# A change to a kernel

A Trainium2 kernel in raw Bass. Each change is traced through the code before it is run; then its result is given, and at the end why.

## The inputs

From the reference program:

~~~python
D_MODEL = 1024
BATCH = 1
SEQ = 512
DEPTH = 2
GRID_W = 64
CTX_LEN = 256
HEAD_DIM = 64
D_MIX = D_MODEL
A_HEADS = D_MIX // (2 * HEAD_DIM)
A_DIM = A_HEADS * HEAD_DIM
B_Q_HEADS = D_MIX // (2 * HEAD_DIM)
B_KV_HEADS = max(1, B_Q_HEADS // 4)
B_Q_DIM = B_Q_HEADS * HEAD_DIM
B_KV_DIM = B_KV_HEADS * HEAD_DIM
C_HEADS = D_MIX // HEAD_DIM
C_DIM = C_HEADS * HEAD_DIM
EVEN_SPLITS = (3 * A_DIM, A_DIM, A_HEADS, A_HEADS, A_HEADS, A_HEADS, B_Q_DIM, B_KV_DIM, B_KV_DIM)
IN_EVEN = sum(EVEN_SPLITS)
IN_ODD = 3 * C_DIM
SHORT_CONV = 3
DELTA_CHUNK = 64
Q_BLOCK = 128
NA_ROWS_MAX = 8
NA_COLS = 16
ROPE_THETA = 10000.0
N_EXPERTS = 16
EXPERT_FF = D_MODEL
EC_CAPACITY = 2
N_EVEN = (DEPTH + 1) // 2
N_ODD = DEPTH // 2
EPS = 1e-6
F32 = jnp.float32
kernel_name = 'hybrid_deltanet_gqa_natten_ecmoe_dit'
~~~

The reference program's inputs, by name, type and shape:

~~~text
x: float32 [1, 512, 1024]
c: float32 [1, 1024]
ctx: float32 [1, 256, 1024]
c_ctx: float32 [1024]
ada_w: float32 [2, 1024, 6144]
ada_b: float32 [2, 6144]
ln1_g: float32 [2, 1024]
ln2_g: float32 [2, 1024]
even_w_in: float32 [1, 1024, 2848]
even_conv_w: float32 [1, 3, 1536]
even_a_log: float32 [1, 2, 8]
even_dt_bias: float32 [1, 2, 8]
even_out_norm_g: float32 [1, 64]
even_q_norm_g: float32 [1, 64]
even_k_norm_g: float32 [1, 64]
even_w_out: float32 [1, 1024, 1024]
odd_w_in: float32 [1, 1024, 3072]
odd_rpb: float32 [1, 16, 15, 31]
odd_w_out: float32 [1, 1024, 1024]
router_w: float32 [2, 1024, 16]
expert_w_gate: float32 [2, 16, 1024, 1024]
expert_w_up: float32 [2, 16, 1024, 1024]
expert_w_down: float32 [2, 16, 1024, 1024]
final_norm_g: float32 [1024]
~~~

## The kernel

This version passes the check below. Parts that the changes do not touch are left out, as marked.

~~~python
from contextlib import ExitStack
import numpy as np
import concourse.bass as bass
from concourse import mybir
from concourse.alu_op_type import AluOpType as ALU
ACT = mybir.ActivationFunctionType
AX = mybir.AxisListType.X
F32 = mybir.dt.float32
P = 128
D = 1024
KT = D // P
CTX, LAT = 256, 512
TOK = CTX + LAT
CT, LT = CTX // P, LAT // P
NT = CT + LT
HD = 64
AH = 8
OH = 16
NE = 16
CAP_L, CAP_C = 2 * LAT // NE, 2 * CTX // NE
EPS = 1e-6
RING = 8
PADL = 64
AW = CTX + 2 * PADL + LAT
LO = CTX + PADL
# ... lines 26 to 44 left out
    sel = np.zeros((P, 8, P), np.float32)
# ... lines 46 to 103 left out
def bc(ap, shape):
    return ap.broadcast_to(shape)
def build(nc, t, out):
    ctx = ExitStack()
    with ctx:
# ... lines 109 to 112 left out
        ps = ctx.enter_context(nc.psum_tensor("ps", [P, 8, 512], F32))
        hs = sb("h", NT * D)
        H = hs[:, :].rearrange("p (t d) -> p t d", t=NT)
        ring_t = sb("ring", RING * D)
        ring = ring_t[:, :].rearrange("p (u n) -> p u n", u=RING)
        base_t = sb("base", 321)
        IDENT, ONES, SLOT, PIDX = base_t[:, 0:P], base_t[:, P:2 * P], base_t[:, 256:320], base_t[:, 320:321]
        gate_t = sb("gates", 4 * D)
        GATE = gate_t[:, :].rearrange("p (w v n) -> p w v n", w=2, v=2)
        modT_t = sb("modT", 2 * 6 * KT)
        modT = modT_t[:, :].rearrange("p (v i k) -> p v i k", v=2, i=6)
# ... lines 124 to 128 left out
        AT = scale_t[:, :].rearrange("p (w v k) -> p w v k", w=2, v=2)
        stat_t = sb("stats", 32)
        eps_t = sb("eps", 2)
        EPSC, ONE = eps_t[:, 0:1], eps_t[:, 1:2]
        WORK = 52900 - NT * D - RING * D - 321 - 4 * D - 96 - 256 - 32 - 32 - 32 - 2 - 1536
        rows_sb = sb("modrows", 3 * 512)
        work = sb("work", WORK)
        def region(first, words, pattern=None, **kw):
            assert first + words <= WORK, (first, words, WORK)
            ap = work[:, first:first + words]
# ... lines 139 to 146 stand in the diff
        stream = []
        def add(kind, *args):
            stream.append((kind, args))
            return len(stream) - 1
        def landed(pe, u):
            pe.wait_ge(w_land[u % RING], 16 * (u // RING + 1))
            return ring[:, u % RING, :]
# ... lines 154 to 159 left out
        ada1_in = sem("ada1_in")
# ... lines 161 to 167 left out
        ROWS = rows_t[:, :].rearrange("p (r n) -> p r n", r=3)
        SEL = region(25000, 8 * P, "p (s m) -> p s m", s=8)
# ... lines 170 to 186 left out
        def ada_finish_pe(pe, l):
            pe.wait_ge(rows_ok, 3 * LB(l) + 2)
            for r in range(2):
                for m in range(4):
                    tr = pe.transpose(ps[:, 3 + r, m * P:(m + 1) * P], ROWS[:, r, m * P:(m + 1) * P], IDENT)
# ... lines 192 to 213 left out
        def ada_finish_dve(dve, l, step):
            dve.wait_ge(modT_mm, 1 * LB(l) + 1)
            for r in range(2):
                for m in range(4):
                    for a in range(2):
                        src = ps[:, 3 + r, m * P:(m + 1) * P].rearrange("p (g b v) -> p g b v", g=2, b=2)
# ... lines 220 to 230 left out
        NORMS = ["n1_0", "n2_0", "n1_1", "n2_1"]
# ... lines 232 to 294 left out
        A = region(0, KT * AW, "p (k t) -> p k t", k=KT)
        XN = region(7168, NT * D, "p (t d) -> p t d", t=NT)
        JUNK = region(13312, 2 * D, "p (b d) -> p b d", b=2)
        QKB = region(7168, NT * 640, "p (t n) -> p t n", t=NT)
        VB = region(11008, NT * P, "p (t n) -> p t n", t=NT)
# ... lines 300 to 313 left out
        PT = region(24648, 2 * TOK, "p (b n) -> p b n", b=2)
# ... lines 315 to 349 left out
        gq_s, gq_max, gq_exp, gq_tr, gq_pta, gq_ptd, gq_pv, gq_o, gq_rinv = (sem(n) for n in (
            "gq_s", "gq_max", "gq_exp", "gq_tr", "gq_pta", "gq_ptd", "gq_pv", "gq_o", "gq_rinv"))
# ... lines 352 to 485 left out
        def btrans_pe(pe):
            for tt in range(NT):
# ... lines 488 to 494 left out
                for c in range(5):
                    tr = pe.transpose(ps[:, b + c // 4, c % 4 * P:(c % 4 + 1) * P], QKB[:, tt, c * P:(c + 1) * P], IDENT)
# ... lines 497 to 503 left out
        def btrans_act(act):
            act.wait_ge(qtp_zero, 1)
            for tt in range(NT):
# ... lines 507 to 509 left out
                nc.scalar.copy(KTB[:, tt * P:(tt + 1) * P], ps[:, 2 * (tt % 2) + 1, 0:P]).then_inc(bqt_act, 1)
        ITEMS = 8 * NT
        def keys(n):
            return CTX if n // 8 < CT else TOK
        def gqa_pe(pe):
            pe.wait_ge(bqt_dve, NT)
            pe.wait_ge(bqt_act, NT)
            def scores(n):
                if n >= 2:
                    pe.wait_ge(gq_exp, n - 1)
                b, q = 2 * (n % 2), QTP[:, n % 8, n // 8 * P:(n // 8 + 1) * P]
                mm = pe.matmul(ps[:, b, 0:min(512, keys(n))], q, KTB[:, 0:min(512, keys(n))], start=True, stop=True)
# ... lines 522 to 527 stand in the diff
                    scores(n + 1)
                pe.wait_ge(gq_exp, n + 1)
                if n >= 1:
                    pe.wait_ge(gq_pta, n)
                    pe.wait_ge(gq_ptd, n)
                nk = keys(n) // P
                for c in range(nk):
                    bank, col = (4 + c // 4, c % 4 * P) if nk > 2 else (4 + c, 0)
                    tr = pe.transpose(ps[:, bank, col:col + P], PB[:, n % 2, c * P:(c + 1) * P], IDENT)
                tr.then_inc(gq_tr, 1)
                if n % 16 == 0 and n >= 16:
                    pe.wait_ge(rows_ok, 3 + n // 16)
                if n == 0:
# ... lines 541 to 555 stand in the diff
                if n >= 2:
                    dve.wait_ge(gq_pv, n - 1)
                m = 512 if keys(n) > CTX else P
                nc.vector.tensor_copy(PT[:, n % 2, 0:m], ps[:, 4, 0:m]).then_inc(gq_ptd, 1)
            def tile_out(tt):
                dve.wait_ge(gq_exp, 8 * tt + 8)
                nc.vector.reciprocal(RINV[:, 8 * tt:8 * tt + 8], RSUM[:, 8 * tt:8 * tt + 8]).then_inc(gq_rinv, 1)
                dve.wait_ge(gq_rinv, tt + 1)
                dve.wait_ge(gq_pv, 8 * tt + 8)
                nc.vector.tensor_tensor(
                    YC[:, tt, 512:1024].rearrange("p (e s d) -> p s e d", e=2, d=HD),
                    ps[:, 6, :].rearrange("p (s e d) -> p s e d", e=2, d=HD),
                    bc(RINV[:, 8 * tt:8 * tt + 8].rearrange("p (s e) -> p s e", e=2).unsqueeze(3), [P, 4, 2, HD]),
                    ALU.mult).then_inc(gq_o, 1)
            for n in range(ITEMS + 1):
                if n < ITEMS:
# ... lines 572 to 574 left out
                    nc.vector.tensor_reduce(NEGM[:, n % 2:n % 2 + 1],
                                            ps[:, 2 * (n % 2):2 * (n % 2) + 2, :].rearrange("p b n -> p (b n)")[:, 0:keys(n)],
# ... lines 577 to 586 stand in the diff
                    act.wait_ge(gq_max, n + 1)
                    if n >= 2:
                        act.wait_ge(gq_tr, n - 1)
                    nc.scalar.activation(PB[:, n % 2, 0:keys(n)],
                                         ps[:, 2 * (n % 2):2 * (n % 2) + 2, :].rearrange("p b n -> p (b n)")[:, 0:keys(n)],
                                         ACT.Exp, bias=NEGM[:, n % 2:n % 2 + 1],
                                         accum_out=RSUM[:, n:n + 1]).then_inc(gq_exp, 1)
                if n >= 1:
                    m = n - 1
                    act.wait_ge(gq_tr, m + 1)
                    if m >= 2:
                        act.wait_ge(gq_pv, m - 1)
                    if keys(m) > CTX:
                        nc.scalar.copy(PT[:, m % 2, 512:768], ps[:, 5, 0:256]).then_inc(gq_pta, 1)
                    else:
                        nc.scalar.copy(PT[:, m % 2, P:2 * P], ps[:, 5, 0:P]).then_inc(gq_pta, 1)
        XS = region(16200, 2 * XW, "p (b n) -> p b n", b=2)
        CV = region(16200 + 2 * XW, 2 * XW, "p (b n) -> p b n", b=2)
        CC = region(7168, 3 * TOK, "p (b n) -> p b n", b=3)
        QKVT = region(20900, NT * 3 * 512, "p (t n) -> p t n", t=NT)
        cv_zero, cv_x, cv_c, cv_s, cv_tr, cv_outd, cv_outa, cv_xc = (sem(n) for n in (
            "cv_zero", "cv_x", "cv_c", "cv_s", "cv_tr", "cv_outd", "cv_outa", "cv_step"))
        def conv_pe(pe):
            def back(c):
# ... lines 611 to 615 left out
                for tt in range(NT):
                    bank, col = (b, (tt - CT) * P) if tt >= CT else (b + 1, tt * P)
                    tr = pe.transpose(ps[:, bank, col:col + P], CC[:, c % 3, tt * P:(tt + 1) * P], IDENT)
# ... lines 619 to 685 left out
        VLO = region(7168, 1024, "p (m n) -> p m n", m=32)
        NB = region(8192, 1024, "p (c r) -> p c r", c=32)
        T64 = region(8192, 1024, "p (t h n) -> p t h n", t=2, h=8)
        WB = region(9216, 1024, "p (i c) -> p i c", i=32)
        VUP = region(10240, 1024, "p (m n) -> p m n", m=32)
# ... lines 691 to 694 left out
        S = region(30504, 1024, "p (d q n) -> p d q n", d=2, q=4)
        DO = heads(31528, HD)
        ATB = region(0, 2048, "p (b h n) -> p b h n", b=2, h=8)
        RR, VN = heads(2048, HD), heads(2560, HD)
# ... lines 699 to 1131 left out
        og_sq, og_ss, og_rt, og_ok, yt_tr, yt_ok, yt_oka, h_back, op_mm, op_ok, op_x = (sem(n) for n in (
            "og_sq", "og_ss", "og_rt", "og_ok", "yt_tr", "yt_ok", "yt_oka", "h_back", "op_mm", "op_ok", "op_x"))
# ... lines 1134 to 1159 left out
        def yt_pe(pe):
            pe.wait_ge(og_ok, NT)
            for k in range(KT):
# ... lines 1163 to 1165 left out
                for tt in range(NT):
                    bank, col = (2 * (k % 2) + 1, tt * P) if tt < CT else (2 * (k % 2), (tt - CT) * P)
                    tr = pe.transpose(ps[:, bank, col:col + P], YC[:, tt, k * P:(k + 1) * P], IDENT)
# ... lines 1169 to 1178 left out
        def outproj_pe(pe, u0, tiles, ycols, mm_sem, ok_sem, base=0):
            for j in range(2 * len(tiles)):
                tt, half = tiles[j // 2], j % 2
# ... lines 1182 to 1192 left out
        def outproj_dve(dve, u0, tiles, mm_sem, prod_sem, ok_sem, w, PROD, base=0):
            n = 2 * len(tiles)
            for j in range(n + 1):
                if j < n:
                    tt, half = tiles[j // 2], j % 2
                    if j < n - 1:
                        dve.wait_ge(mm_sem, max(base - 1, 0) + j + 1)
                    else:
                        dve.wait_ge(w_free, u0 + KT)
                    v = 1 if tt < CT else 0
                    nc.vector.tensor_tensor(PROD[:, j % 4, :], ps[:, 4 + j % 4, :], GATE[:, w, v, half * 512:half * 512 + 512],
                                            ALU.mult).then_inc(ok_sem, 1)
                if j >= 1:
                    tt, half = tiles[(j - 1) // 2], (j - 1) % 2
                    dve.wait_ge(ok_sem, base + j)
                    hh = H[:, tt, half * 512:half * 512 + 512]
                    nc.vector.tensor_tensor(hh, hh, PROD[:, (j - 1) % 4, :], ALU.add).then_inc(prod_sem, 1)
        XM = region(0, NT * D, "p (t d) -> p t d", t=NT)
# ... lines 1211 to 1238 stand in the diff
            return range(NT) if l == 0 else range(CT, NT)
        def pick_pe(pe, l):
            n = NORMS[2 * l + 1]
            pe.wait_ge(mo["wr"], 16 * (l + 1))
# ... lines 1243 to 1250 left out
            mm.then_inc(mo["lg"], 1)
            pe.wait_ge(mo["aff"], l + 1)
            for tt in tiles_of(l):
                if tt < CT:
                    tr = pe.transpose(ps[0:C0 + NE, 6, tt * P:(tt + 1) * P], AFFC[:, tt, :], IDENT)
                else:
                    tr = pe.transpose(ps[0:NE, 5, (tt - CT) * P:(tt - CT + 1) * P], AFF[:, tt, :], IDENT)
            tr.then_inc(mo["aft"], 1)
            pe.wait_ge(mo["sid"], 2 * l + 2)
            n = C0 + NE if l == 0 else NE
            pe.transpose(ps[:, 4, 0:n], PICKF[0:n, :], IDENT[0:n, 0:n])
            pe.transpose(ps[:, 5, 0:n], TOPS[0:n, :], IDENT[0:n, 0:n]).then_inc(mo["sidt"], 1)
        def pick_act(act, l):
            t0 = tiles_of(l)[0]
            act.wait_ge(mo["sm_sub"], l + 1)
# ... lines 1266 to 1274 stand in the diff
            last.then_inc(mo["ste"], 1)
        def pick_dve(dve, l, step):
            t0, n = tiles_of(l)[0], len(tiles_of(l))
            rows = C0 + NE if l == 0 else NE
            dve.wait_ge(mo["lg"], l + 1)
# ... lines 1280 to 1294 left out
            nc.vector.tensor_tensor(AFF[:, CT:, :], LG[:, CT:, :], bc(MX[:, 2, CT:NT].unsqueeze(2), [P, LT, NE]),
                                    ALU.mult).then_inc(mo["aff"], 1)
            dve.wait_ge(mo["aft"], l + 1)
            if l == 0:
                nc.vector.tensor_copy(ROWS0[C0:C0 + NE, 0:CTX], ps[C0:C0 + NE, 6, 0:CTX])
            step(nc.vector.tensor_copy(ROWS0[0:NE, :], ps[0:NE, 5, 0:LAT]))
            for r in range(CAP_L // 8):
                some = slice(0, rows if r < CAP_C // 8 else NE)
                row, top, pick = ROWS0[some, :], TOPS[some, 8 * r:8 * r + 8], PICKU[some, 8 * r:8 * r + 8]
                step(nc.vector.max(top, row))
                last = nc.vector.max_index(pick, top, row)
                if r + 1 < CAP_L // 8:
# ... lines 1307 to 1496 stand in the diff
                    for k in range(KT):
                        for e in range(2):
                            j = u0 + 16 * m + 2 * k + e
                            sp.wait_ge(w_free, j - RING + 1 + p * 48)
                            src = t[name][l].rearrange("(q e) r n -> q e r n", e=2)
                            src = src[bass.ds(p, 1), e, k * P:(k + 1) * P, :].rearrange("q r n -> (q r) n")
                            sp.dma_start(ring[:, j % RING, :], src).then_inc(w_land[j % RING], 16)
        U_MOE = [len(stream), 0]
# ... lines 1505 to 1508 left out
        for kind in ("oq", "ok", "wv", "wout1"):
            for c in range(KT):
                add(kind, c)
        U_MOE[1] = len(stream) + OFF
        AO = region(0, KT * AW, "p (k t) -> p k t", k=KT)
        QO = region(7168, OH * LAT, "p (h t) -> p h t", h=OH)
# ... lines 1515 to 1519 left out
        OP = region(4096, 2 * 512, "p (b n) -> p b n", b=2)
        OPT = region(5120, 2 * 512, "p (b n) -> p b n", b=2)
        OPROD = region(0, 4 * 512, "p (b n) -> p b n", b=4)
        OB = region(29696, 2 * 512, "p (b n) -> p b n", b=2)
# ... lines 1524 to 1526 left out
        YO = QO
# ... lines 1528 to 1615 left out
            def values(n):
                j, h, g = n // OH, n % OH, n // 8
                pe.wait_ge(gq_pta, GB0 + n + 1)
                if n % 8 == 0 and g >= 2:
                    pe.wait_ge(gq_o, GO0 + g - 1)
                for c in range(4):
                    m = c if c < 2 else CT + j + c - 2
                    mm = pe.matmul(ps[:, 5 + g % 2, n % 8 * HD:(n % 8 + 1) * HD], OPT[:, n % 2, c * P:(c + 1) * P],
                                   VO[:, m, h * HD:(h + 1) * HD], start=(c == 0), stop=(c == 3))
                mm.then_inc(gq_pv, 1)
# ... lines 1626 to 1643 left out
        def oatt_dve(dve, step):
# ... lines 1645 to 1654 left out
            def turned(g):
                dve.wait_ge(o_yt, g + 1)
                j, half = g // 2, g % 2
                nc.vector.tensor_copy(YO[:, 4 * half:4 * half + 4, j * P:(j + 1) * P],
                                      ps[:, 7, :].rearrange("p (k n) -> p k n", k=4)).then_inc(o_yc, 1)
# ... lines 1660 to 1676 left out
        def rows_dve(dve):
            dve.wait_ge(o_yc, OITEMS // 8)
            for i in range(LT):
                src = YO[:, 0:KT, :].rearrange("p k (c r) -> p k r c", r=8)[:, :, 2 * i:2 * i + 2, :]
# ... lines 1681 to 1708 left out
        def odd_dve(dve, step):
# ... lines 1710 to 1717 left out
            outproj_dve(dve, U_OUT1, list(range(CT, NT)), op_mm, op_x, op_ok, 0, OPROD, OP0)
            dve.wait_ge(op_x, OP0 + 2 * LT)
        def odd_act(act):
            ada_finish_act(act, 1)
            norm_act(act, "n1_1", range(NT), OJUNK, True, 0, AO,
                     lambda act, i: act.wait_ge(mp["back"], 32))
# ... lines 1724 to 1731 stand in the diff
                if q >= 4:
                    pool.wait_ge(gq_max, GB0 + 4 * (q - 4) + 4)
                j = q // 4
                kind = (0, 1, 1, 2)[j]
                pool.dma_start(BIAS[:, q % 4], t["bias"][kind, :, 4 * (q % 4):4 * (q % 4) + 4, :]).then_inc(o_bias[q % 4], 16)
        FIN = region(0, LT * D, "p (t d) -> p t d", t=LT)
        def final_act(act):
            act.wait_ge(mp["back"], 48)
            for i in range(LT):
                if i >= 2:
                    act.wait_ge(sq_ok, 3 * NT + LT + i - 1)
# ... lines 1743 to 1755 left out
        def stream_units(sp, lo, hi, off):
            for u in range(lo, hi):
                kind, args = stream[u]
# ... lines 1759 to 1809 left out
        def _(pe):
# ... lines 1811 to 1827 left out
            pe.wait_ge(gq_exp, ITEMS)
            pe.wait_ge(gq_o, NT)
# ... lines 1830 to 1833 left out
            pe.wait_ge(yt_ok, KT)
            pe.wait_ge(yt_oka, KT)
# ... lines 1836 to 1846 stand in the diff
            nc.vector.memset(EPSC, EPS)
            nc.vector.memset(ONE, 1.0).then_inc(dve_eps, 1)
            nc.vector.memset(A[:, :, CTX:LO], 0.0)
            nc.vector.memset(A[:, :, LO + LAT:AW], 0.0)
# ... lines 1851 to 1864 left out
            dve.wait_ge(h_back, 32)
            outproj_dve(dve, U_OUT0, list(range(NT)), op_mm, op_x, op_ok, 0, PROD)
# ... lines 1867 to 1877 stand in the diff
            act.wait_ge(small_in, 32)
            act.wait_ge(sT_zero, 1)
            nc.scalar.activation(sT[:, :, 0:2], cT.rearrange("p (k v) -> p k v", v=2), ACT.Silu).then_inc(s_silu, 1)
# ... lines 1881 to 1893 left out
            gated_act(act)
            yt_act(act)
# ... lines 1896 to 1907 stand in the diff
            nc.gpsimd.memset(sT_t[:, :], 0.0).then_inc(sT_zero, 1)
            pool.wait_ge(am_ok, KT)
# ... lines 1910 to 1913 left out
            pool.dma_start(rows_t[:, :], t["adab"][1]).then_inc(ada1_in, 16)
# ... lines 1915 to 1918 left out
            pool.dma_start(H[:, 0:CT, :], t["ctx"].rearrange("(t p) d -> p t d", p=P)).then_inc(h_back, 16)
            pool.dma_start(H[:, CT:NT, :], t["x"].rearrange("(t p) d -> p t d", p=P)).then_inc(h_back, 16)
# ... lines 1921 to 1932 stand in the diff
    arrays = lay_out({name: np.asarray(value) for name, value in inputs.items()})
    nc = _bacc.Bacc("TRN2", target_bir_lowering=False, num_devices=1)
    t = {name: nc.dram_tensor(name, list(value.shape), F32, kind="ExternalInput").ap() for name, value in arrays.items()}
    out = nc.dram_tensor("out", [LAT, D], F32, kind="ExternalOutput").ap()
    build(nc, t, out)
    result = _run(nc, [arrays], core_ids=[0])
    return result.results[0]["out"].reshape(1, LAT, D)
~~~

## The check

Each version is built for the chip and then run in the instruction-level simulator with its race detector on. The run must end, and the outputs must be finite and agree with the reference within bounds. A version can fail by a data race, a semaphore race, a deadlock, NaN or inf, wrong values, a read of memory that it has not written, or a refusal by the build. The simulator fills memory that was never written with NaN and refuses most reads of bytes that still belong to an earlier tile.

## Change 1, to the kernel above

~~~diff
--- before.py
+++ after.py
@@ -139,8 +139,7 @@
             return ap.rearrange(pattern, **kw) if pattern else ap
         gb_rows = nc.dram_tensor("gb_rows", [32, TOK], F32, kind="Internal").ap()
         xm_rows = nc.dram_tensor("xm_rows", [TOK, D], F32, kind="Internal").ap()
-        hl_rows = nc.dram_tensor("hl_rows", [LAT, D], F32, kind="Internal").ap()
-        hc_rows = nc.dram_tensor("hc_rows", [CTX, D], F32, kind="Internal").ap()
+        h_rows = nc.dram_tensor("h_rows", [TOK, D], F32, kind="Internal").ap()
         attn_rows = nc.dram_tensor("attn_rows", [2 * NT, P, AH * P], F32, kind="Internal").ap()
         w_land = [sem(f"w_land{s}") for s in range(RING)]
         w_free = sem("w_free")
@@ -522,6 +521,16 @@
                 if keys(n) > 512:
                     mm = pe.matmul(ps[:, b + 1, 0:keys(n) - 512], q, KTB[:, 512:keys(n)], start=True, stop=True)
                 mm.then_inc(gq_s, 1)
+            def values(n):
+                nk, kv = keys(n) // P, n % 2
+                pe.wait_ge(gq_pta, n + 1)
+                pe.wait_ge(gq_ptd, n + 1)
+                if n % 8 == 0 and n >= 8:
+                    pe.wait_ge(gq_o, n // 8)
+                for c in range(nk):
+                    mm = pe.matmul(ps[:, 6, n % 8 * HD:(n % 8 + 1) * HD], PT[:, n % 2, c * P:(c + 1) * P],
+                                   VB[:, c, kv * HD:(kv + 1) * HD], start=(c == 0), stop=(c == nk - 1))
+                mm.then_inc(gq_pv, 1)
             scores(0)
             for n in range(ITEMS):
                 if n + 1 < ITEMS:
@@ -541,15 +550,9 @@
                     pe.wait_ge(g_act, 1)
                     pe.wait_ge(g_rowT, 1)
                 ada_matmuls(pe, 1, n, 7)
-                pe.wait_ge(gq_pta, n + 1)
-                pe.wait_ge(gq_ptd, n + 1)
-                if n % 8 == 0 and n >= 8:
-                    pe.wait_ge(gq_o, n // 8)
-                kv = n % 2
-                for c in range(nk):
-                    mm = pe.matmul(ps[:, 6, n % 8 * HD:(n % 8 + 1) * HD], PT[:, n % 2, c * P:(c + 1) * P],
-                                   VB[:, c, kv * HD:(kv + 1) * HD], start=(c == 0), stop=(c == nk - 1))
-                mm.then_inc(gq_pv, 1)
+                if n >= 1:
+                    values(n - 1)
+            values(ITEMS - 1)
         def gqa_dve(dve, step):
             def copy_p(n):
                 dve.wait_ge(gq_tr, n + 1)
@@ -577,10 +580,11 @@
                                             AX, ALU.max, negate=True).then_inc(gq_max, 1)
                 if n >= 1:
                     copy_p(n - 1)
-                if n >= 1 and n % 8 == 0:
+                if n >= 9 and n % 8 == 1:
                     tile_out(n // 8 - 1)
                 if n >= 1 and n % 16 == 0:
                     ada_rows_dve(dve, 1, n // 16 - 1, 7)
+            tile_out(NT - 1)
         def gqa_act(act):
             for n in range(ITEMS + 1):
                 if n < ITEMS:
@@ -1211,28 +1215,35 @@
         AM = region(6144, KT * AW, "p (k t) -> p k t", k=KT)
         MJ = region(13312, 2 * D, "p (b d) -> p b d", b=2)
         XP = region(6144, 1024, "p (k s) -> p k s", k=KT)
-        XSC = region(7168, 512, "p (k s) -> p k s", k=KT)
-        HID, HIDC = region(7680, D), region(8704, D)
+        HID = region(7680, D)
         HT = region(9728, 1024, "p (k s) -> p k s", k=KT)
-        HTC = region(10752, 512, "p (k s) -> p k s", k=KT)
-        SIL, SILC = region(26624, D), region(27648, D)
+        SIL = region(26624, D)
         WR = region(28672, KT * NE, "p (k e) -> p k e", k=KT)
         LG, AFF = (region(28800 + 96 * i, 96, "p (t e) -> p t e", t=NT) for i in range(2))
         MX = region(29088, 24, "p (w t) -> p w t", w=4)
-        XG, XGC = region(13312, D), region(14336, D)
-        YL0, YC0 = region(18432, D), region(19456, D)
+        CAP = CAP_L + CAP_C
+        XP0 = region(6144, KT * 2 * CAP, "p (k e s) -> p k e s", k=KT, e=2)
+        HID0 = region(7680, 2 * D, "p (e n) -> p e n", e=2)
+        HT0 = region(9728, KT * 2 * CAP, "p (k e s) -> p k e s", k=KT, e=2)
+        XG0 = region(13312, 2 * D, "p (e n) -> p e n", e=2)
+        XG = region(13312, D)
+        GATE0 = region(15360, D)
+        Y0 = region(18432, 2 * D, "p (e n) -> p e n", e=2)
+        YL0 = region(18432, D)
+        SIL0 = region(26624, 2 * D, "p (e n) -> p e n", e=2)
         TOPS = region(20480, 2 * CAP_L)
         PICKF = region(20608, 2 * CAP_L)
         PICKU = region(20736, CAP_L).bitcast(mybir.dt.uint32)
-        TOKL, TOKC = (region(20800 + 8 * i, 8).bitcast(mybir.dt.uint32) for i in range(2))
-        WSL, WSC = region(20816, 8), region(20824, 8)
-        TOKH, TOKX = (region(20832 + NE * i, NE).bitcast(mybir.dt.uint32) for i in range(2))
+        TOKL = region(20800, 8).bitcast(mybir.dt.uint32)
+        WSL = region(20808, 8)
+        TOK0 = region(20816, NE).bitcast(mybir.dt.uint32)
+        W0 = region(20832, NE)
         AFFC = region(20880, CT * 48, "p (t e) -> p t e", t=CT)
         ROWS0 = region(29128, LAT)
         C0 = 32
         MOE = "wr lg sm_sub sm_exp aff aft sid sidt sg ste".split()
         mo = {n: sem("mo_" + n) for n in MOE}
-        pair_sems = ("x_mm xs sil hid ht_mm ht yl xsc htc yc got stored addl addc back").split()
+        pair_sems = ("x_mm xs sil hid ht_mm ht yl got stored added back gate0").split()
         mp = {n: sem("mp_" + n) for n in pair_sems}
         NPAIR = NE // 2
         def tiles_of(l):
@@ -1266,9 +1277,9 @@
             nc.scalar.activation(LG[:, t0:, :], LG[:, t0:, :], ACT.Exp).then_inc(mo["sm_exp"], 1)
             act.wait_ge(mo["sidt"], l + 1)
             if l == 0:
-                for e in range(2):
-                    r = slice(CAP_C * e, CAP_C * e + CAP_C)
-                    nc.scalar.copy(WSC[r, :], ps[r, 5, C0 + e:C0 + NE:2])
+                nc.scalar.copy(W0[0:CAP_L, :], ps[0:CAP_L, 5, 0:NE])
+                nc.scalar.copy(W0[CAP_L:CAP, :], ps[CAP_L:CAP, 5, C0:C0 + NE]).then_inc(mo["ste"], 1)
+                return
             for e in range(2):
                 r = slice(CAP_L * e, CAP_L * e + CAP_L)
                 last = nc.scalar.copy(WSL[r, :], ps[r, 5, e:NE:2])
@@ -1307,190 +1318,232 @@
                     step(nc.vector.match_replace(row, top, row, -1.0))
             step(last)
             if l == 0:
-                nc.vector.tensor_copy(TOPS[C0:C0 + NE, CAP_C:2 * CAP_C], TOPS[C0:C0 + NE, 0:CAP_C])
-                twice = bc(PICKU[C0:C0 + NE, 0:CAP_C].unsqueeze(1), [NE, 2, CAP_C])
-                nc.vector.tensor_copy(PICKF[C0:C0 + NE, 0:2 * CAP_C].rearrange("p (e s) -> p e s", e=2), twice)
+                nc.vector.tensor_copy(TOPS[C0:C0 + NE, CAP_L:CAP], TOPS[C0:C0 + NE, 0:CAP_C])
+                nc.vector.tensor_copy(PICKF[C0:C0 + NE, CAP_L:CAP], PICKU[C0:C0 + NE, 0:CAP_C])
             nc.vector.tensor_copy(TOPS[0:NE, CAP_L:2 * CAP_L], TOPS[0:NE, 0:CAP_L]).then_inc(mo["sid"], 1)
             twice = bc(PICKU[0:NE, :].unsqueeze(1), [NE, 2, CAP_L])
             nc.vector.tensor_scalar(PICKF[0:NE, :].rearrange("p (e s) -> p e s", e=2), twice, float(CTX), None, ALU.add) \
                 .then_inc(mo["sid"], 1)
             dve.wait_ge(mo["sidt"], l + 1)
-            for e in range(2):
-                r = slice(CAP_L * e, CAP_L * e + CAP_L)
-                nc.vector.tensor_copy(TOKL[r, :], ps[r, 4, e:NE:2])
-                if l == 0:
-                    r = slice(CAP_C * e, CAP_C * e + CAP_C)
-                    nc.vector.tensor_copy(TOKC[r, :], ps[r, 4, C0 + e:C0 + NE:2])
             if l == 0:
-                nc.vector.tensor_copy(TOKX[0:CAP_C, :], ps[0:CAP_C, 4, C0:C0 + NE])
-            nc.vector.tensor_scalar(TOKH[0:CAP_L, :], ps[0:CAP_L, 4, 0:NE], float(-CTX), None, ALU.add).then_inc(mo["sg"], 1)
+                nc.vector.tensor_copy(TOK0[CAP_L:CAP, :], ps[CAP_L:CAP, 4, C0:C0 + NE])
+            else:
+                for e in range(2):
+                    r = slice(CAP_L * e, CAP_L * e + CAP_L)
+                    nc.vector.tensor_copy(TOKL[r, :], ps[r, 4, e:NE:2])
+            nc.vector.tensor_copy(TOK0[0:CAP_L, :], ps[0:CAP_L, 4, 0:NE]).then_inc(mo["sg"], 1)
         def rows_sync(sp, l):
             for n, i in enumerate(tiles_of(l)):
                 sp.wait_ge(op_x, OP0 * l + 2 * n + 2)
-                to = hc_rows[i * P:(i + 1) * P, :] if i < CT else hl_rows[(i - CT) * P:(i - CT + 1) * P, :]
-                sp.dma_start(to, H[:, i, :]).then_inc(mp["stored"], 16)
+                sp.dma_start(h_rows[i * P:(i + 1) * P, :], H[:, i, :]).then_inc(mp["stored"], 16)
             for n, i in enumerate(tiles_of(l)):
                 sp.wait_ge(xn_ok, before(NORMS[2 * l + 1])[1] + n + 1)
                 sp.dma_start(xm_rows[i * P:(i + 1) * P, :], XM[:, i, :]).then_inc(mp["stored"], 16)
-        def turned(l, p):
-            return 2 * p + 1 if l == 0 else 2 * NPAIR + p + 1
-        def siluds(l, p):
-            return 2 * p + 2 if l == 0 else 2 * NPAIR + p + 1
-        def hidden(l, p, part):
-            return 3 * p + part + 1 if l == 0 else 3 * NPAIR + 2 * p + part + 1
-        def moe_pe(pe, l, u0):
-            def product(p, m, lat_src, ctx_src, bank, bank_c):
+        def weights(pe, u0, m, k, p):
+            us = []
+            for e in range(2):
+                j = u0 + 16 * m + 2 * k + e
+                pe.wait_ge(w_land[j % RING], 16 * (j // RING + 1) + p * (16 * 48 // RING))
+                us.append(ring[:, j % RING, :])
+            return us
+        def at(picks):
+            return bass.IndirectOffsetOnAxis(ap=picks, axis=0)
+        def wide(bank, k):
+            return ps[:, bank + k // 5, k % 5 * CAP:(k % 5 + 1) * CAP]
+        def moe0_pe(pe, u0):
+            def product(p, m, src, bank):
                 for k in range(KT):
-                    us = []
+                    us = weights(pe, u0, m, k, p)
                     for e in range(2):
-                        j = u0 + 16 * m + 2 * k + e
-                        pe.wait_ge(w_land[j % RING], 16 * (j // RING + 1) + p * (16 * 48 // RING))
-                        us.append(ring[:, j % RING, :])
+                        if m == 2 and k == 0:
+                            pe.wait_ge(mp["ht"], 4 * p + 2 * e + 2)
+                        for n in range(2):
+                            mm = pe.matmul(ps[0:CAP, bank + 2 * e + n, :], src[:, k, e, :], us[e][:, n * 512:(n + 1) * 512],
+                                           start=(k == 0), stop=(k == KT - 1))
+                        mm.then_inc(w_free, 1)
+            def turn_tokens(p):
+                pe.wait_ge(mp["got"], 32 * p + 32)
+                for e in range(2):
+                    for k in range(KT):
+                        tr = pe.transpose(wide(2 * e, k), XG0[0:CAP, e, k * P:(k + 1) * P], IDENT[0:CAP, 0:CAP])
+                    tr.then_inc(mp["x_mm"], 1)
+            def pair(p):
+                pe.wait_ge(mp["xs"], p + 1)
+                product(p, 0, XP0, 0)
+                if p > 0:
+                    pe.wait_ge(mp["yl"], 2 * p)
+                product(p, 1, XP0, 4)
+                if p + 1 < NPAIR:
+                    pe.wait_ge(mp["sil"], 2 * p + 2)
+                    turn_tokens(p + 1)
+                for e in range(2):
+                    for k in range(KT):
+                        if k % 4 == 0:
+                            pe.wait_ge(mp["hid"], 4 * p + 2 * e + k // 4 + 1)
+                        tr = pe.transpose(wide(4 + 2 * e, k), HID0[0:CAP, e, k * P:(k + 1) * P], IDENT[0:CAP, 0:CAP])
+                        if k == 4 or k == KT - 1:
+                            tr.then_inc(mp["ht_mm"], 1)
+                product(p, 2, HT0, 4)
+            pe.wait_ge(mo["ste"], 1)
+            pe.wait_ge(mo["sg"], 1)
+            turn_tokens(0)
+            for p in range(NPAIR):
+                pair(p)
+            pe.wait_ge(mp["yl"], 2 * NPAIR)
+        def moe0_act(act, u0):
+            for p in range(NPAIR):
+                act.wait_ge(w_free, u0 + 16 + p * 48)
+                for e in range(2):
+                    nc.scalar.activation(SIL0[0:CAP, e, :].rearrange("p (b n) -> p b n", b=2), ps[0:CAP, 2 * e:2 * e + 2, :],
+                                         ACT.Silu).then_inc(mp["sil"], 1)
+                for e in range(2):
+                    for b in range(2):
+                        act.wait_ge(mp["ht_mm"], 4 * p + 2 * e + b + 1)
+                        k = slice(0, 5) if b == 0 else slice(5, KT)
+                        n = k.stop - k.start
+                        nc.scalar.copy(HT0[:, k, e, :], ps[:, 4 + 2 * e + b, 0:n * CAP].rearrange("p (k s) -> p k s", k=n)) \
+                            .then_inc(mp["ht"], 1)
+            act.wait_ge(mp["added"], 32 * NPAIR)
+            for r, c in ((slice(CT, NT), slice(CTX, TOK)), (slice(0, CT), slice(0, CTX))):
+                act.dma_start(H[:, r, :], h_rows[c, :].rearrange("(t p) d -> p t d", p=P)).then_inc(mp["back"], 16)
+        def moe0_dve(dve, u0):
+            def tokens(p):
+                dve.wait_ge(mp["x_mm"], 2 * p + 2)
+                both = ps[:, 0:4, :].rearrange("p (e b) n -> p e b n", e=2)
+                for k in range(KT):
+                    for v, c in ((0, slice(0, CAP_L)), (1, slice(CAP_L, CAP))):
+                        src = both[:, :, k // 5, k % 5 * CAP + c.start:k % 5 * CAP + c.stop]
+                        last = nc.vector.tensor_scalar(XP0[:, k, :, c], src, AT[:, 1, v, k:k + 1], modT[:, v, 3, k:k + 1],
+                                                       ALU.mult, ALU.add)
+                last.then_inc(mp["xs"], 1)
+            tokens(0)
+            for p in range(NPAIR):
+                dve.wait_ge(w_free, u0 + 32 + p * 48)
+                for e in range(2):
+                    dve.wait_ge(mp["sil"], 2 * p + e + 1)
+                    for half in range(2):
+                        c = slice(512 * half, 512 * half + 512)
+                        nc.vector.tensor_tensor(HID0[0:CAP, e, c], ps[0:CAP, 4 + 2 * e + half, :], SIL0[0:CAP, e, c], ALU.mult) \
+                            .then_inc(mp["hid"], 1)
+                if p + 1 < NPAIR:
+                    tokens(p + 1)
+                dve.wait_ge(w_free, u0 + 48 + p * 48)
+                if p == 0:
+                    dve.wait_ge(mo["ste"], 1)
+                    dve.wait_ge(mp["gate0"], 2)
+                else:
+                    dve.wait_ge(mp["added"], 32 * p)
+                for e in range(2):
+                    nc.vector.scalar_tensor_tensor(Y0[0:CAP, e, :].rearrange("p (b n) -> p b n", b=2),
+                                                   ps[0:CAP, 4 + 2 * e:6 + 2 * e, :], W0[0:CAP, 2 * p + e:2 * p + e + 1],
+                                                   GATE0[0:CAP].rearrange("p (b n) -> p b n", b=2), ALU.mult, ALU.mult) \
+                        .then_inc(mp["yl"], 1)
+        def moe0_pool(pool):
+            def gather(p):
+                for e in range(2):
+                    pool.indirect_dma_start(XG0[0:CAP, e, :], None, xm_rows, at(TOK0[0:CAP, 2 * p + e:2 * p + e + 1])) \
+                        .then_inc(mp["got"], 16)
+            pool.wait_ge(mp["stored"], 2 * 16 * NT)
+            pool.wait_ge(mo["sg"], 1)
+            gather(0)
+            pool.dma_start(SEL, t["sel"].rearrange("p (s m) -> p s m", s=8)).then_inc(ada1_in, 16)
+            nc.gpsimd.tensor_copy(GATE0[0:CAP_L], GATE[0:CAP_L, 1, 0, :]).then_inc(mp["gate0"], 1)
+            nc.gpsimd.tensor_copy(GATE0[CAP_L:CAP], GATE[CAP_L:CAP, 1, 1, :]).then_inc(mp["gate0"], 1)
+            for p in range(NPAIR):
+                if p + 1 < NPAIR:
+                    pool.wait_ge(mp["x_mm"], 2 * p + 2)
+                    gather(p + 1)
+                for e in range(2):
+                    pool.wait_ge(mp["yl"], 2 * p + e + 1)
+                    if p + e > 0:
+                        pool.wait_ge(mp["added"], 16 * (2 * p + e))
+                    pool.indirect_dma_start(h_rows, at(TOK0[0:CAP, 2 * p + e:2 * p + e + 1]), Y0[0:CAP, e, :], None,
+                                            compute_op=ALU.add).then_inc(mp["added"], 16)
+        def moe_pe(pe, u0):
+            def product(p, m, src, bank):
+                for k in range(KT):
+                    us = weights(pe, u0, m, k, p)
                     for n in range(2):
                         for e in range(2):
-                            mm = pe.matmul(ps[64 * e:64 * e + 64, bank + n, :], lat_src[:, k, 64 * e:64 * e + 64],
+                            mm = pe.matmul(ps[64 * e:64 * e + 64, bank + n, :], src[:, k, 64 * e:64 * e + 64],
                                            us[e][:, n * 512:(n + 1) * 512], start=(k == 0), stop=(k == KT - 1))
-                            if l == 1 and n == 1:
+                            if n == 1:
                                 mm.then_inc(w_free, 1)
-                    if l == 0:
-                        for n in range(2):
-                            for e in range(2):
-                                mm = pe.matmul(ps[32 * e:32 * e + 32, bank_c + n, :], ctx_src[:, k, 32 * e:32 * e + 32],
-                                               us[e][:, n * 512:(n + 1) * 512], start=(k == 0), stop=(k == KT - 1))
-                                if n == 1:
-                                    mm.then_inc(w_free, 1)
             def turn_tokens(p):
-                pe.wait_ge(mp["got"], 32 * p + 32 if l == 0 else 32 * NPAIR + 16 * p + 16)
+                pe.wait_ge(mp["got"], 32 * NPAIR + 16 * p + 16)
                 for k in range(KT):
                     tr = pe.transpose(ps[:, k // 4, k % 4 * P:(k % 4 + 1) * P], XG[:, k * P:(k + 1) * P], IDENT)
                 tr.then_inc(mp["x_mm"], 1)
-                if l == 0:
-                    for k in range(KT):
-                        tr = pe.transpose(ps[:, 4, k * 64:(k + 1) * 64], XGC[0:64, k * P:(k + 1) * P], IDENT[0:64, 0:64])
-                    tr.then_inc(mp["x_mm"], 1)
             def pair(p):
-                pe.wait_ge(mp["xs"], NPAIR * l + p + 1)
-                if l == 0:
-                    pe.wait_ge(mp["xsc"], p + 1)
-                product(p, 0, XP, XSC, 0, 4)
+                pe.wait_ge(mp["xs"], NPAIR + p + 1)
+                product(p, 0, XP, 0)
                 if p > 0:
-                    pe.wait_ge(mp["yl"], NPAIR * l + p)
-                    if l == 0:
-                        pe.wait_ge(mp["yc"], p)
-                product(p, 1, XP, XSC, 2, 6)
+                    pe.wait_ge(mp["yl"], 2 * NPAIR + p)
+                product(p, 1, XP, 2)
                 if p + 1 < NPAIR:
-                    pe.wait_ge(mp["sil"], siluds(l, p))
+                    pe.wait_ge(mp["sil"], 2 * NPAIR + p + 1)
                     turn_tokens(p + 1)
                 for half in range(2):
-                    pe.wait_ge(mp["hid"], hidden(l, p, half))
+                    pe.wait_ge(mp["hid"], 4 * NPAIR + 2 * p + half + 1)
                     for k in range(4 * half, 4 * half + 4):
                         tr = pe.transpose(ps[:, 2 + half, k % 4 * P:(k % 4 + 1) * P], HID[:, k * P:(k + 1) * P], IDENT)
                     tr.then_inc(mp["ht_mm"], 1)
-                if l == 0:
-                    pe.wait_ge(mp["hid"], hidden(l, p, 2))
-                    for k in range(KT):
-                        tr = pe.transpose(ps[:, 6, k * 64:(k + 1) * 64], HIDC[0:64, k * P:(k + 1) * P], IDENT[0:64, 0:64])
-                    tr.then_inc(mp["ht_mm"], 1)
-                    pe.wait_ge(mp["htc"], p + 1)
-                pe.wait_ge(mp["ht"], 2 * NPAIR * l + 2 * p + 2)
-                product(p, 2, HT, HTC, 2, 6)
-            pe.wait_ge(mo["ste"], l + 1)
-            pe.wait_ge(mo["sg"], l + 1)
+                pe.wait_ge(mp["ht"], 4 * NPAIR + 2 * p + 2)
+                product(p, 2, HT, 2)
+            pe.wait_ge(mo["ste"], 2)
+            pe.wait_ge(mo["sg"], 2)
             turn_tokens(0)
             for p in range(NPAIR):
                 pair(p)
-            pe.wait_ge(mp["yl"], NPAIR * (l + 1))
-            if l == 0:
-                pe.wait_ge(mp["yc"], NPAIR)
-        def moe_act(act, l, u0):
-            def tokens(p):
-                if l == 0:
-                    act.wait_ge(mp["x_mm"], turned(l, p) + 1)
-                    for k in range(KT):
-                        last = nc.scalar.activation(XSC[:, k, :], ps[:, 4, k * 64:(k + 1) * 64], ACT.Identity,
-                                                    scale=AT[:, 1, 1, k:k + 1], bias=modT[:, 1, 3, k:k + 1])
-                    last.then_inc(mp["xsc"], 1)
-            tokens(0)
+        def moe_act(act, u0):
             for p in range(NPAIR):
                 act.wait_ge(w_free, u0 + 16 + p * 48)
                 nc.scalar.activation(SIL.rearrange("p (b n) -> p b n", b=2), ps[:, 0:2, :], ACT.Silu).then_inc(mp["sil"], 1)
-                if l == 0:
-                    nc.scalar.activation(SILC[0:64].rearrange("p (b n) -> p b n", b=2), ps[0:64, 4:6, :], ACT.Silu) \
-                        .then_inc(mp["sil"], 1)
                 for half in range(2):
-                    act.wait_ge(mp["ht_mm"], hidden(l, p, half))
+                    act.wait_ge(mp["ht_mm"], 4 * NPAIR + 2 * p + half + 1)
                     nc.scalar.copy(HT[:, 4 * half:4 * half + 4, :].rearrange("p k s -> p (k s)"), ps[:, 2 + half, :]) \
                         .then_inc(mp["ht"], 1)
-                if p + 1 < NPAIR:
-                    tokens(p + 1)
-            act.wait_ge(mp["addl"], 32 * NPAIR * (l + 1))
-            act.dma_start(H[:, CT:NT, :], hl_rows.rearrange("(t p) d -> p t d", p=P)).then_inc(mp["back"], 16)
-            if l == 0:
-                act.wait_ge(mp["addc"], 32 * NPAIR)
-                act.dma_start(H[:, 0:CT, :], hc_rows.rearrange("(t p) d -> p t d", p=P)).then_inc(mp["back"], 16)
-        def moe_dve(dve, l, u0):
+            act.wait_ge(mp["added"], 64 * NPAIR)
+            act.dma_start(H[:, CT:NT, :], h_rows[CTX:TOK, :].rearrange("(t p) d -> p t d", p=P)).then_inc(mp["back"], 16)
+        def moe_dve(dve, u0):
             def tokens(p):
-                dve.wait_ge(mp["x_mm"], turned(l, p))
+                dve.wait_ge(mp["x_mm"], 2 * NPAIR + p + 1)
                 for k in range(KT):
                     last = nc.vector.tensor_scalar(XP[:, k, :], ps[:, k // 4, k % 4 * P:(k % 4 + 1) * P],
                                                    AT[:, 1, 0, k:k + 1], modT[:, 0, 3, k:k + 1], ALU.mult, ALU.add)
                 last.then_inc(mp["xs"], 1)
             tokens(0)
             for p in range(NPAIR):
-                dve.wait_ge(mp["sil"], siluds(l, p))
+                dve.wait_ge(mp["sil"], 2 * NPAIR + p + 1)
                 dve.wait_ge(w_free, u0 + 32 + p * 48)
                 for half in range(2):
                     c = slice(512 * half, 512 * half + 512)
                     nc.vector.tensor_tensor(HID[:, c], ps[:, 2 + half, :], SIL[:, c], ALU.mult).then_inc(mp["hid"], 1)
-                if l == 0:
-                    nc.vector.tensor_tensor(HIDC[0:64].rearrange("p (b n) -> p b n", b=2), ps[0:64, 6:8, :],
-                                            SILC[0:64].rearrange("p (b n) -> p b n", b=2), ALU.mult).then_inc(mp["hid"], 1)
-                    dve.wait_ge(mp["ht_mm"], hidden(l, p, 2))
-                    nc.vector.tensor_copy(HTC.rearrange("p k s -> p (k s)"), ps[:, 6, :]).then_inc(mp["htc"], 1)
                 if p + 1 < NPAIR:
                     tokens(p + 1)
                 dve.wait_ge(w_free, u0 + 48 + p * 48)
                 if p == 0:
-                    dve.wait_ge(mo["ste"], l + 1)
+                    dve.wait_ge(mo["ste"], 2)
                 else:
-                    dve.wait_ge(mp["addl"], 32 * (NPAIR * l + p))
-                    if l == 0:
-                        dve.wait_ge(mp["addc"], 32 * p)
+                    dve.wait_ge(mp["added"], 32 * (NPAIR + p))
                 nc.vector.scalar_tensor_tensor(YL0.rearrange("p (b n) -> p b n", b=2), ps[:, 2:4, :], WSL[:, p:p + 1],
                                                GATE[:, 1, 0, :].rearrange("p (b n) -> p b n", b=2), ALU.mult, ALU.mult) \
                     .then_inc(mp["yl"], 1)
-                if l == 0:
-                    nc.vector.scalar_tensor_tensor(YC0[0:64].rearrange("p (b n) -> p b n", b=2), ps[0:64, 6:8, :],
-                                                   WSC[0:64, p:p + 1],
-                                                   GATE[0:64, 1, 1, :].rearrange("p (b n) -> p b n", b=2), ALU.mult, ALU.mult) \
-                        .then_inc(mp["yc"], 1)
-        def moe_pool(pool, l):
-            def at(picks):
-                return bass.IndirectOffsetOnAxis(ap=picks, axis=0)
+        def moe_pool(pool):
             def gather(p):
                 pool.indirect_dma_start(XG, None, xm_rows, at(TOKL[:, p:p + 1])).then_inc(mp["got"], 16)
-                if l == 0:
-                    pool.indirect_dma_start(XGC[0:64], None, xm_rows, at(TOKC[0:64, p:p + 1])).then_inc(mp["got"], 16)
-            pool.wait_ge(mp["stored"], 16 * (2 * NT if l == 0 else 2 * NT + 2 * LT))
-            pool.wait_ge(mo["sg"], l + 1)
+            pool.wait_ge(mp["stored"], 16 * (2 * NT + 2 * LT))
+            pool.wait_ge(mo["sg"], 2)
             gather(0)
-            if l == 0:
-                pool.dma_start(SEL, t["sel"].rearrange("p (s m) -> p s m", s=8)).then_inc(ada1_in, 16)
             for p in range(NPAIR):
                 if p + 1 < NPAIR:
-                    pool.wait_ge(mp["x_mm"], turned(l, p) + (1 if l == 0 else 0))
+                    pool.wait_ge(mp["x_mm"], 2 * NPAIR + p + 1)
                     gather(p + 1)
-                done = NPAIR * l + p
+                pool.wait_ge(mp["yl"], 2 * NPAIR + p + 1)
                 for e in range(2):
-                    r = slice(CAP_L * e, CAP_L * e + CAP_L)
-                    pool.wait_ge(mp["yl"], done + 1) if e == 0 else pool.wait_ge(mp["addl"], 32 * done + 16)
-                    pool.indirect_dma_start(hl_rows, at(TOKH[0:CAP_L, 2 * p + e:2 * p + e + 1]), YL0[r], None, compute_op=ALU.add) \
-                        .then_inc(mp["addl"], 16)
-                    if l == 0:
-                        r = slice(CAP_C * e, CAP_C * e + CAP_C)
-                        pool.wait_ge(mp["yc"], p + 1) if e == 0 else pool.wait_ge(mp["addc"], 32 * p + 16)
-                        pool.indirect_dma_start(hc_rows, at(TOKX[0:CAP_C, 2 * p + e:2 * p + e + 1]), YC0[r], None,
-                                                compute_op=ALU.add).then_inc(mp["addc"], 16)
+                    pool.wait_ge(mp["added"], 32 * (NPAIR + p) + 16 * e)
+                    pool.indirect_dma_start(h_rows, at(TOK0[0:CAP_L, 2 * p + e:2 * p + e + 1]), YL0[64 * e:64 * e + 64], None,
+                                            compute_op=ALU.add).then_inc(mp["added"], 16)
         def moe_sync(sp, l, u0):
             with sp.Fori(0, NPAIR) as p:
                 for m, name in enumerate(("expert_w_gate", "expert_w_up", "expert_w_down")):
@@ -1724,8 +1777,7 @@
             oproj_act(act)
             oatt_act(act)
         def odd_pool(pool):
-            pool.wait_ge(mp["addl"], 32 * NPAIR)
-            pool.wait_ge(mp["addc"], 32 * NPAIR)
+            pool.wait_ge(mp["added"], 32 * NPAIR)
             nc.gpsimd.memset(QO, 0.0).then_inc(o_zero, 1)
             pool.wait_ge(w_free, U_OV + KT)
             for q in range(OITEMS // 4):
@@ -1836,11 +1888,11 @@
             outproj_pe(pe, U_OUT0, list(range(NT)), lambda tt: lambda k: YT[:, k, tt * P:(tt + 1) * P], op_mm, op_ok)
             norm_pe(pe, "n2_0", range(NT), XM, True)
             pick_pe(pe, 0)
-            moe_pe(pe, 0, U_MOE[0])
+            moe0_pe(pe, U_MOE[0])
             odd_pe(pe)
             norm_pe(pe, "n2_1", range(CT, NT), XM, False)
             pick_pe(pe, 1)
-            moe_pe(pe, 1, U_MOE[1])
+            moe_pe(pe, U_MOE[1])
         @block.vector
         def _(dve):
             step = Chain(dve, dve_step)
@@ -1867,11 +1919,11 @@
             dve.wait_ge(op_x, 2 * NT)
             norm_dve(dve, "n2_0", range(NT), XM, 1, AM)
             pick_dve(dve, 0, step)
-            moe_dve(dve, 0, U_MOE[0])
+            moe0_dve(dve, U_MOE[0])
             odd_dve(dve, step)
             norm_dve(dve, "n2_1", range(CT, NT), XM, 1, AM)
             pick_dve(dve, 1, step)
-            moe_dve(dve, 1, U_MOE[1])
+            moe_dve(dve, U_MOE[1])
             final_dve(dve)
         @block.scalar
         def _(act):
@@ -1896,12 +1948,12 @@
             norm_act(act, "n2_0", range(NT), MJ, True, 1, AM,
                      lambda act, i: act.wait_ge(op_x, 2 * i + 2))
             pick_act(act, 0)
-            moe_act(act, 0, U_MOE[0])
+            moe0_act(act, U_MOE[0])
             odd_act(act)
             norm_act(act, "n2_1", range(CT, NT), MJ, False, 1, AM,
                      lambda act, i: act.wait_ge(op_x, OP0 + 2 * i + 2))
             pick_act(act, 1)
-            moe_act(act, 1, U_MOE[1])
+            moe_act(act, U_MOE[1])
             final_act(act)
         @block.gpsimd
         def _(pool):
@@ -1921,12 +1973,12 @@
             pool.wait_ge(gate_ok, 4)
             pool.wait_ge(w_free, U_MOE[0])
             pool.dma_start(WR, t["router"][0].rearrange("p (k e) -> p k e", k=KT)).then_inc(mo["wr"], 16)
-            moe_pool(pool, 0)
+            moe0_pool(pool)
             odd_pool(pool)
             pool.wait_ge(op_mm, OP0)
             pool.dma_start(FING, t["fin_g"].partition_broadcast(P)).then_inc(fin_in, 16)
             pool.dma_start(WR, t["router"][1].rearrange("p (k e) -> p k e", k=KT)).then_inc(mo["wr"], 16)
-            moe_pool(pool, 1)
+            moe_pool(pool)
 def kernel(**inputs):
     import concourse.bacc as _bacc
     from concourse.bass_utils import run_bass_kernel_spmd as _run
~~~

### Trace

1. The hunks, in order.
 - `hl_rows`/`hc_rows` become one DRAM tensor `h_rows[TOK, D]`.
 - `gqa_pe`: the PV matmuls move into `values(n)`, issued one item late (bank 6, `PT`, `gq_pv`). `gqa_dve`: `tile_out` moves from n%8==0 to n%8==1, plus one call after the loop.
 - Layer-0 MoE tiles are rebuilt for 96 tokens per expert: `XP0`, `HID0`, `HT0`, `XG0`, `GATE0`, `Y0`, `SIL0`, `TOK0`, `W0`. Semaphores `xsc htc yc addl addc` go; `added` and `gate0` come.
 - `pick_act` and `pick_dve` fill `W0` and `TOK0`.
 - New `moe0_*` bodies use banks 0-7. `moe_*` becomes layer 1 only with new bases. `odd_pool` and the call sites follow.

2. GQA on PE. Iteration n issues `scores(n+1)`, the transposes of n into banks 4/5, then `values(n-1)`. The transposes wait `gq_pta`, `gq_ptd` >= n, so banks 4/5 have been drained of n-1. `values(0)` in iteration 1 waits both at 1, already met. For `PT`: `copy_p(n)` waits `gq_pv` >= n-1, meaning `values(n-2)`, issued in iteration n-1 before the transposes of n. The ACT copy of m has the same wait. Slot n%2 is therefore free when it is rewritten, and no wait points at a later PE item.

3. Can `tile_out` and `values` lock? `values(8)`, in iteration 9, waits `gq_o` >= 1. DVE reaches `tile_out(0)` at n=9, after the max of 9 (`scores(9)`, PE iteration 8) and `copy_p(8)` (transposes of iteration 8). It waits `gq_pv` >= 8, that is `values(7)`, iteration 8. All of these precede the blocked PE point. Tiles 0-4 run at n=9,17,25,33,41. The last, `tile_out(5)`, follows n=48 and needs `gq_pv` 48 from `values(ITEMS - 1)`, whose waits at 48 are met by `copy_p(47)` and the last ACT copy. At n=16 PE waits `rows_ok`; the DVE work before `ada_rows_dve` needs only `gq_pv` 14, from PE iteration 14. The insides of `ada_rows_dve` are left out, but it gains no printed dependency on the moved matmuls. No cycle appears.

4. Space, in words. `XP0` 6144-7680, `HID0` 7680-9728, `HT0` 9728-11264, `XG0` 13312-15360, `GATE0` 15360-16384, `Y0` 18432-20480, `TOPS` 20480, `PICKF` 20608, `PICKU` 20736-20800, `TOKL` to 20808, `WSL` to 20816, `TOK0` to 20832, `W0` to 20848, then `AFFC` 20880-20976. `SIL0` 26624-28672 stops at `WR`. Nothing live overlaps. `GATE0` is the new extent. Its writes come after pool waits `stored` >= 2*16*NT, so earlier norms and out-projection are finished.

5. Picks, with C0=32. `TOPS` context columns 64:96 are a copy of 0:32, so after the transpose `ps[64:96, 5, 32:48]` holds context weights. `PICKF` context columns 64:96 give `ps[64:96, 4, 32:48]`. Latent rows get +256, context rows none; `xm_rows` and `h_rows` both put context at 0-255, so one index serves both. Each expert's 96 indices are distinct, since `match_replace` removes winners and the two ranges are disjoint.

6. Does the transpose now read unwritten bytes? Context columns 0:64 of `PICKF` and 32:64 of `TOPS` are no longer written by the copies. The full-width transposes already took rows 16-31 of those words, whose fillers are not printed either (`PICKF` rows 16-31 have no printed write). They lie in one shared `work` tensor, and earlier writers of 20480-20736 are left out. A small doubt remains. The outputs of these columns themselves, such as `ps[0:64, 4, 32:48]`, are never read.

7. Pair 0 on PE. `turn_tokens(0)` waits `got` 32 (two gathers) and writes banks 0-3: five slots of 96 = 480 fp32 in the first bank of each expert, three in the second. `tokens(0)` waits `x_mm` 2 and reads [128,2,64] and [128,2,32] with the v=0 and v=1 scales. Gate product: banks 0-3, M=96, N=512, one bank per group. `w_free` rises once per expert per k: 16 per product, 48 per pair, in ring-unit order, matching `u0 + 16 + p * 48`.

8. Up product goes to banks 4-7 while ACT reads 0-3. PE then waits `sil` 2 before `turn_tokens(1)` overwrites 0-3. `hid` rises four per pair. Transposes k=0-3 enter bank 4+2e after half 0 has been read; k=4 and k=5-7 wait half 1. So bank 5+2e is not written while DVE reads it. ACT copies bank 4+2e after k==4 signals and bank 5+2e after k==7. Product 2, k=0, waits `ht` 2 for e=0 and 4 for e=1, so each expert's two banks are drained first. The Trainium skill's PSUM page makes any two-engine overlap in a bank and quadrant an error; none is reached here.

9. Reuse in a middle pair, p=3. `XP0` for p=4 waits `x_mm` 10, after both products of p=3. `HID0` waits `w_free` u0+32+144, past the p=2 transposes. `HT0` follows `ht_mm` of p=3, after product 2 of p=2. `SIL0` follows product 0, which waits `xs` 4, incremented after DVE's `HID0` work of p=2. PE's up product waits `yl` 6. `Y0` waits `added` 96, all six earlier scatters.

10. Pool. `gather(p + 1)` waits `x_mm` 2p+2, so `XG0` is consumed. Scatter e waits `yl` 2p+e+1 and `added` 16*(2p+e): one accumulate is in flight, which answers the DMA page's warning about accumulates on the same bytes and about intermediate semaphore counts. DVE's first output waits `gate0` 2; the pool copies precede the loop. PE's need for gather p+1 depends only on scatters of p-1, already enabled. p=7 skips the next gather and turn, and no `tokens(8)` follows.

11. Layer-1 bases: `x_mm` 16, `xs` 8, `sil` 16, `hid` 32, `ht_mm` 32, `ht` 32, `yl` 16, `got` 256, `added` 256. The new expressions use 2, 1, 2, 4, 4, 4, 2, 32, 32 times NPAIR: equal. ACT ends at 64*8 = 512. `back` stays 32 then 48. `ste` and `sg` rise once per layer, the early `return` included.

12. Legality. Starts 0 and 64 with 64, 32 or 96 partitions; gathers write SBUF; GpSimd touches only SBUF; the `Y0` operation has one PSUM tensor input. The removed `yc`, `htc`, `xsc` waits guarded tiles that are gone.

13. No failure was reached. The riskiest new access is the reuse of banks 4-7 by the `HID0` transposes, closed by `pe.wait_ge(mp["hid"], 4 * p + 2 * e + k // 4 + 1)`. The leftover pick columns of step 6 keep some doubt. The forecast is a pass.

Verdict before the run: it passes the check (chance of passing: 82 in 100).

### Result

The version failed with a data race.

~~~text
RaceCondition: Serialization hazard (Pool instruction with Q7 core 4 reading SBUF partitions 64-79 then Pool instruction with Q7 core 0 reading SBUF partitions 64-79): the earlier instruction completes at semaphore $231 >= 32 and engine Pool has only waited for $231 >= 0 when the current instruction issues; two Q7 cores both reading, or both writing, the same 16 SBUF partitions at the same time can corrupt data and hang the Pool engine (seen on trn2 hardware). Make the Pool engine wait for the earlier instruction's completion before it issues the current one.
Earlier instruction:
I-13275 :  PL DMACopy out=[dt.float32@work_sb_set+14336:[[32161, 96], [1, 1024]]] in=[dt.float32@xm_rows_set:[[1024, 768], [1, 1024]], dt.uint32@work_sb_set+20817:[[32161, 96], [1, 1]], R[Pool_last_index_13273]] queue=qPoolDynamic mode=Copy oob_is_err=True cce_op=AluOpType.bypass single_packet=False ant_dge_precooked=False  update:S[mp_got]+=16
Current instruction:
I-13278 :  PL TensorCopy out=[dt.float32@work_sb_set+2073664:[[32161, 32], [1, 1024]]] in=[dt.float32@gates_sb_set+265216:[[4096, 32], [1, 1024]]]  update:S[mp_gate0]++1
~~~

## Trying a fix

The earlier instruction is `gather(0)` for e=1: output 14336 is `XG0` plus 1024, indices 20817 are `TOK0` column 1. It completes at `mp_got` 32; Pool has waited for 0. Its core 4 reads indices in partitions 64-79. The current instruction is the second `GATE0` copy: input 265216 = 64*4096+3072, output 2073664 = 64*32161+15360. Cores are counted from the operand's start, so starting at `CAP_L` gives partitions 64-79 to core 0. The change's `GATE[CAP_L:CAP, 1, 1, :]` copy set this off. `gather(1)` would meet the same mismatch afterwards, since `x_mm` says nothing of the copy. The repair must remove the shifted mapping on both sides. Copying the context gate to 0:96 first, then the latent gate over 0:64, starts both at 0; their overlap needs a `gate0` wait.

~~~diff
--- before.py
+++ after.py
@@ -1448,6 +1448,7 @@
             gather(0)
             pool.dma_start(SEL, t["sel"].rearrange("p (s m) -> p s m", s=8)).then_inc(ada1_in, 16)
+            nc.gpsimd.tensor_copy(GATE0[0:CAP], GATE[0:CAP, 1, 1, :]).then_inc(mp["gate0"], 1)
+            pool.wait_ge(mp["gate0"], 1)
             nc.gpsimd.tensor_copy(GATE0[0:CAP_L], GATE[0:CAP_L, 1, 0, :]).then_inc(mp["gate0"], 1)
-            nc.gpsimd.tensor_copy(GATE0[CAP_L:CAP], GATE[CAP_L:CAP, 1, 1, :]).then_inc(mp["gate0"], 1)
             for p in range(NPAIR):
                 if p + 1 < NPAIR:
~~~

Both copies and all `TOK0` index reads start at partition 0, so one core serves each group of 16. The new wait orders the overwrite; `gate0` still ends at 2, and DVE's wait covers both copies. The context copy also reads `GATE` rows 0-63, as the version before the change did. No space is added. The remaining risk is a second fault that this early stop hid in the new MoE bodies or layer 1, so a pass is likely but not sure. Chance of passing: 80 in 100.

The patched version passed the check.

The run confirms that the race is gone and the outputs agree in the simulator; the patched version was not run on a chip. The patch cures the fault: the gathers and both copies now give every 16-partition group to one core. It gives up a possible overlap of the two copies and writes 64 rows of `GATE0` twice. The printed Pool compute lines show no other shifted start. The reverse pair with `gather(1)` was never reported by a run. The try said that the repair must remove the shifted mapping; that is too strong. By the message's own advice, Pool waits for the earlier instruction's completion, on `mp["got"]` before the shifted copy and on `mp["gate0"]` before `gather(1)`, would also keep the cores apart.

## Why change 1 failed

The rule is the message's own: two Q7 cores may not both read, or both write, the same 16 partitions at the same time. The Trainium skill's GPSIMD page supports its basis, that consecutive Pool instructions are no barrier between cores.

Before the change the printed layer-0 Pool body issued only DMAs, and DVE read `GATE` directly, so no compute instruction with a shifted start stood beside the gathers.

A chip is exposed too: the message reports corruption and hangs seen on trn2, though this kernel was not run there.

The trace in hindsight. Step 10 went wrong. It used the copies only as producers for DVE ("the pool copies precede the loop") and never set them against the instructions in front of them on Pool. Program order on that queue was taken as enough.

Step 12 listed "Starts 0 and 64" as legal and stopped there. Start 64 was the clue, with the gathers' index operand `TOK0[0:CAP, ...]` starting at 0 and no Pool wait on `mp["got"]` between.

Step 13 was wrong as a result: a failure was there to be reached, and the riskiest new access was the shifted copy, not the reuse of banks 4-7.

The other counts recomputed here hold: the layer-1 bases of step 11, the word ranges of step 4, and the `tile_out` trips of step 3. The leftover columns of step 6 were a doubt, not a fault: the patched version leaves `pick_dve` and the transposes alone, and it passed.

To carry over. When a change leaves a GpSimd compute instruction next to Pool instructions whose operands start at other partitions, map its Q7 cores from its own operand's start. Compare them with the neighbouring Pool instructions, gathers included, and look for a Pool wait on the earlier one's completion wherever different cores touch the same 16 partitions.
